# A change to a kernel

A Trainium2 kernel in raw Bass. Each change is traced through the code before it is run; then its result is given, and at the end why.

## The inputs

From the reference program:

~~~python
D_MODEL = 1024
BATCH = 1
SEQ = 1024
DEPTH = 1
N_MIXERS = 4
EPS = 1e-6
SB_HEADS = 16
SB_HEAD_DIM = D_MODEL // SB_HEADS
SB_WIDTH = SB_HEADS * SB_HEAD_DIM
SB_BLOCK = 128
HG_HEAD_DIM = 128
HG_WIDTH = D_MODEL
HG_HEADS = HG_WIDTH // HG_HEAD_DIM
HG_CHUNK = 64
M2_WIDTH = 2 * D_MODEL
M2_HEAD_DIM = 64
M2_HEADS = M2_WIDTH // M2_HEAD_DIM
M2_GROUPS = 8
M2_STATE = 128
M2_CONV = 4
M2_CHUNK = 128
M2_CONV_DIM = M2_WIDTH + 2 * M2_GROUPS * M2_STATE
M2_IN = M2_WIDTH + M2_CONV_DIM + M2_HEADS
RET_HEADS = 4
RET_QK_DIM = D_MODEL // RET_HEADS
RET_V_WIDTH = 2 * D_MODEL
RET_V_DIM = RET_V_WIDTH // RET_HEADS
RET_CHUNK = 128
RET_ROT_BASE = 10000.0
RET_IN = 2 * D_MODEL + 2 * RET_V_WIDTH
kernel_name = "hybrid_interleaved_sb_hgrn2_ssd_retention"
F32 = jnp.float32
_drawn_inputs = setup_inputs
def setup_inputs(seed: int = 0) -> dict:
    key = jax.random.key(seed)
    ks = jax.random.split(key, 24)
    nA, nB, nC, nD = (_layers_of(m) for m in range(N_MIXERS))
    def w(k, shape, fan_in):
        return jax.random.normal(k, shape, F32) * (fan_in ** -0.5)
    def gain(k, shape):
        return 1.0 + 0.02 * jax.random.normal(k, shape, F32)
    dt0 = jnp.exp(jax.random.uniform(ks[12], (nC, M2_HEADS), F32, math.log(1e-3), math.log(1e-1)))
    return {
        "x": jax.random.normal(ks[0], (BATCH, SEQ, D_MODEL), F32),
        "norm_g": gain(ks[1], (DEPTH, D_MODEL)),
        "sb_w_in": w(ks[2], (nA, D_MODEL, 4 * SB_WIDTH), D_MODEL),
        "sb_w_out": w(ks[3], (nA, SB_WIDTH, D_MODEL), SB_WIDTH),
        "hg_w_in": w(ks[4], (nB, D_MODEL, 4 * HG_WIDTH), D_MODEL),
        "hg_lb_logits": 0.5 * jax.random.normal(ks[5], (DEPTH, HG_WIDTH), F32),
        "hg_norm_g": gain(ks[6], (nB, HG_WIDTH)),
        "hg_w_out": w(ks[7], (nB, HG_WIDTH, D_MODEL), HG_WIDTH),
        "m2_w_in": w(ks[8], (nC, D_MODEL, M2_IN), D_MODEL),
        "m2_conv_w": w(ks[9], (nC, M2_CONV, M2_CONV_DIM), M2_CONV),
        "m2_conv_b": 0.02 * jax.random.normal(ks[10], (nC, M2_CONV_DIM), F32),
        "m2_dt_bias": dt0 + jnp.log(-jnp.expm1(-dt0)),
        "m2_a_log": jnp.log(jax.random.uniform(ks[13], (nC, M2_HEADS), F32, 1.0, 16.0)),
        "m2_d": gain(ks[14], (nC, M2_HEADS)),
        "m2_norm_g": gain(ks[15], (nC, M2_WIDTH)),
        "m2_w_out": w(ks[16], (nC, M2_WIDTH, D_MODEL), M2_WIDTH),
        "ret_w_in": w(ks[17], (nD, D_MODEL, RET_IN), D_MODEL),
        "ret_w_out": w(ks[18], (nD, RET_V_WIDTH, D_MODEL), RET_V_WIDTH),
        "final_g": gain(ks[19], (D_MODEL,)),
    }
def setup_inputs(seed=0):
    import zlib
    import numpy as np
    out = dict(_drawn_inputs(seed))
    spreads = {}
    factors = {'norm_g': 4.656, 'final_g': 2.838}
    for name, (base, spread) in spreads.items():
        noise = np.random.default_rng([zlib.crc32(name.encode()), seed]).standard_normal(out[name].shape)
        drawn = base * np.exp(spread * noise) if base else spread * noise
        out[name] = __import__('jax').numpy.asarray(drawn.astype(out[name].dtype))
    for name, factor in factors.items():
        out[name] = (out[name] * factor).astype(out[name].dtype)
    return out
~~~

## The kernel

This version passes the check below. Parts that the changes do not touch are left out, as marked.

~~~python
from contextlib import ExitStack
import concourse.bass as bass
from concourse import mybir
ALU = mybir.AluOpType
ACT = mybir.ActivationFunctionType
F32 = mybir.dt.float32
F32R = mybir.dt.float32r
U8 = mybir.dt.uint8
P = 128
D = 1024
S = 1024
HEADS = 16
HD = D // HEADS
PAIRS = HEADS // 2
KB = D // P
HALF = 512
GQ = HALF // P
SLOTS = 16
EPS = 1e-6
SCALE = HD ** -0.5
UNITS0 = 3
T_PER_PAIR, AV_PER_PAIR = 26, 24
# ... lines 23 to 36 left out
STEADY, LAST = plan(True), plan(False)
FIRST_SKIPS = 8
def t_base(p):
    if isinstance(p, int) and p == PAIRS:
        return t_base(PAIRS - 1) + T_PER_PAIR - 2
    return T_PER_PAIR * p + (2 - FIRST_SKIPS)
def av_base(p):
    return AV_PER_PAIR * p - FIRST_SKIPS
def is_last(p):
    return isinstance(p, int) and p == PAIRS - 1
def is_tail(p):
    return isinstance(p, int) and p == PAIRS
def is_first(p):
    return isinstance(p, int) and p == 0
def wait(eng, sem, value):
    if not isinstance(value, int) or value > 0:
        eng.wait_ge(sem, value)
def units_at(p, s):
    if isinstance(p, int) and (p == 0 and s < 4 or p == PAIRS and s >= 4):
        return []
    return (LAST if isinstance(p, int) and p >= PAIRS - 1 else STEADY)[s][1]
def av_at(p, s):
    if s > 0:
        return units_at(p, s - 1)
    return [] if is_first(p) else [(-1, -1, 1, 0, GQ - 1)]
def v_t_at(p, s):
    return None if isinstance(p, int) and p >= PAIRS - 1 else STEADY[s][0]
def proj_slots(p):
    return range(SLOTS // 2) if is_last(p) else range(SLOTS)
def proj_part(p, s):
    if is_last(p):
        return s // 4, 2 * (s % 4), 2 * (s % 4) + 1
    return (s % 4) // 2, 4 * (s % 2), 4 * (s % 2) + 3
def kind_of(p, s):
    return "g" if is_last(p) else "kvqg"[s // 4]
def evac_at(p, s):
    if s % 2 or is_tail(p) or (is_first(p) and s == 0):
        return None
    number = 2 * UNITS0 + 8 * p + s // 2 - 1
    if s == 0:
        return "g", 1, number
    if is_last(p):
        return ("g", s // 4 - 1, 2 * UNITS0 + 8 * p + s // 4 - 1) if s in (4, 8) else None
    return kind_of(p, s - 1), ((s - 1) % 4) // 2, number
def gate_at(p, s):
    evac = evac_at(p, s)
    if not evac or evac[0] != "g":
        return None
    return evac[1], 2 * p - 1 if s == 0 else 2 * p + evac[1]
PROLOGUE = (("k", 0), ("v", 0), ("k", 1), ("v", 1), ("q", 0), ("q", 1))
X_ACT = [(3, 0), (3, 1), (6, 0), (7, 0), (6, 1), (7, 1)]
X_DVE = [(0, 0), (1, 0), (2, 0), (0, 1), (1, 1), (2, 1), (4, 0), (5, 0), (4, 1), (5, 1)]
X_SCALED = {piece: (of, at + 1) for of, pieces in enumerate((X_DVE, X_ACT)) for at, piece in enumerate(pieces)}
XT_BEHIND = 3
WARM_UP = 34
BANKS = 5
LAST_TILE = 2 * KB - 1
PIECES = (slice(0, HALF // 2), slice(HALF // 2, HALF))
ACT_COLS = 344
LAST_PIECES = (slice(ACT_COLS, 684), slice(684, S))
def pieces_of(n):
    return PIECES if n == LAST_TILE else (slice(0, HALF),)
PARTIAL_TILES = 3
ORDER = [*range(PARTIAL_TILES, KB), *range(PARTIAL_TILES), *range(KB, 2 * KB)]
EARLY = [(n, b) for n in [*range(PARTIAL_TILES), *ORDER[:BANKS]] for b in range(PAIRS - 1)]
EARLY_BY_SLOT = {(PAIRS - 1, s): n for s, n in zip(range(8, 16), (7, 3, 2, 2, 4, 3, 4, 3))}
EARLY_BY_SLOT |= {(PAIRS, s): 4 for s in range(5)}
X_COUNT = [sum(ORDER[m] >= PARTIAL_TILES for m in range(at % 4, at + 1, 4)) for at in range(2 * KB)]
PARTIAL_SLOTS = (8, 11, 13)
WO_RING = 4
WO_BY_SLOT = {1: (0,), 2: (1,), 3: (2,), 4: (3,), 5: (4,), 6: (5,), 7: (6,), 9: (7,)}
LATE_LO = 8
WO_TAIL = {1: (8, 9), 2: (10,), 3: (11,), 4: (12, 13)}
WO_AFTER = (14, 15)
LATE_GATES = {1: 0, 10: 4, 11: 8}
def z_offset(i):
    return 2 * P if P * (i + 1) == HALF + P else 0
def stick_breaking_layer(nc, x, norm_g, w_in, w_out, final_g, out):
    o_hi_dram = nc.dram_tensor("o_hi_scratch", [PAIRS, P, S], F32).ap()
    o_lo_dram = nc.dram_tensor("o_lo_scratch", [PAIRS, P, S], F32).ap()
    with ExitStack() as ctx:
        def sb(name, shape, dt=F32):
            return ctx.enter_context(nc.sbuf_tensor(name, shape, dt))
        def ps(name, shape, dt=F32):
            return ctx.enter_context(nc.psum_tensor(name, shape, dt))
        def sem(name):
            return ctx.enter_context(nc.semaphore(name))
        hT = sb("hT", [P, 2, KB, S], F32R)
        arena = sb("arena", [P, 2, 4, 2 * S], F32R)
        w_raw = sb("w_raw", [P, 2, HALF])
        a_g = [sb("a_group0", [P, GQ, HALF]), sb("a_group1", [P, GQ, S])]
        aT = sb("aT", [P, 2, 2, HALF], F32R)
        aT_pad = sb("aT_pad", [P, 2, 2 * P], F32R)
        stage = sb("stage", [P, 2, HALF])
        gate = sb("gate", [P, S])
        oT = sb("oT", [P, S])
        o_split = sb("o_split", [P, 2, HALF], F32R)
        ident = sb("ident", [P, P])
        rest = sb("rest", [P, 2, S + 1])
        restart = sb("restart", [P, S], U8)
        g_col = sb("g_col", [P, KB])
        ssq = sb("ssq", [P, 2 * KB])
        rstd = sb("rstd", [P, KB])
        mean_sq = sb("mean_sq", [P, KB])
        newton = sb("newton", [P, KB])
        eps_col = sb("eps_col", [P, 1])
        with nc.sbuf_tensor("w_split", [P, 2, 2, KB, P], F32R) as w_split:
            pass
        wo_raw = sb("wo_raw", [P, WO_RING, HALF])
        x_blocks = ([a_g[1][:, b, :] for b in range(4)]
                    + [a_g[0][:, 2 * b:2 * b + 2, :].rearrange("p a n -> p (a n)") for b in range(2)]
                    + [rest[:, b, 0:S] for b in range(2)])
        def x_piece(b, part):
            return x_blocks[b][:, part * HALF:(part + 1) * HALF]
        def q_of(par, hh):
            return arena[:, par, 0, hh * S:(hh + 1) * S]
        def k_of(par, hh, swapped):
            return arena[:, par, 2 if swapped else 1, hh * S:(hh + 1) * S]
        def v_of(par):
            return arena[:, par, 3, :].rearrange("p (b x d) -> p b x d", b=KB, x=4)
        def w_out_of(half, hl):
            return arena[:, half, 2 * hl:2 * hl + 2, :].rearrange("p a (b n) -> p (a b) n", n=HALF)
        z_ps = [ps(f"z_ps{b}", [P, S]) for b in range(2)]
        t_ps = [ps(f"t_ps{b}", [P, HALF]) for b in range(2)]
        proj_ps = ps("proj_ps", [P, HALF])
        o_ps = ps("o_ps", [P, HALF])
        z_banks = [z[:, c:c + HALF] for z in z_ps for c in (0, HALF)]
        y_banks = [proj_ps] + z_banks
        x_loaded = [sem(f"x_loaded{b}") for b in range(KB)]
        g_loaded = sem("g_loaded")
        consts_ready = sem("consts_ready")
        restart_ready = sem("restart_ready")
# ... lines 169 to 178 left out
        w_hi = sem("w_hi")
        w_ready = sem("w_ready")
        proj_done = sem("proj_done")
# ... lines 182 to 187 left out
        z_ready = sem("z_ready")
# ... lines 189 to 203 left out
        wo_loaded = [sem(f"wo_loaded{b}") for b in range(WO_RING)]
        wo_hi = sem("wo_hi")
        wo_ready = sem("wo_ready")
# ... lines 207 to 218 left out
        out_ready = sem("out_ready")
        out_ready_act = sem("out_ready_act")
        last_rough = sem("last_rough")
        stored = [sem(f"stored{b}") for b in range(2)]
        table_loaded = sem("table_loaded")
        x_squared_dve = sem("x_squared_dve")
        block = ctx.enter_context(nc.Block())
        def wait_wo(eng, n):
            eng.wait_ge(wo_loaded[n % WO_RING], 16 * (n // WO_RING + 1))
            eng.wait_ge(z_ready, SLOTS * (PAIRS - 1 + n // KB))
        def wait_values(eng, n):
            if n % KB >= KB // 2:
                eng.wait_ge(av_done, AV_PER_PAIR * (PAIRS - 1 + n // KB))
        def wo_lo_part(engine, n):
            engine.tensor_tensor(w_out_of(n // KB, 1)[:, n % KB, :], wo_raw[:, n % WO_RING, :],
                                 w_out_of(n // KB, 0)[:, n % KB, :].bitcast(F32), ALU.subtract
                                 ).then_inc(wo_ready, 1)
        def home_of(n):
            return w_raw[:, n, :] if n < 2 else stage[:, n - 2, :]
        def squares_of(n, piece):
            column = n if piece == 0 else KB
            return ssq[:, column:column + 1]
        y_half = a_g[1][:, :, :].rearrange("p a (b n) -> p (a b) n", b=2)
        def y_of(n):
            return y_half[:, n, :] if n < KB else gate[:, (n % 2) * HALF:(n % 2 + 1) * HALF]
        def out_of(b):
            return [stage[:, 0, :], stage[:, 1, :]] if b % 2 else [oT[:, 0:HALF], oT[:, HALF:S]]
        last_out = stage[:, :, :].rearrange("p a n -> p (a n)")
        def split_of(p, half):
            if is_tail(p):
                cols = slice(half * HALF, (half + 1) * HALF)
                return hT[:, 0, PAIRS - 1, cols], hT[:, 1, PAIRS - 1, cols]
            return o_split[:, 0, :], o_split[:, 1, :]
        def load_x_block(eng, b):
            eng.dma_start(x_blocks[b], x[b * P:(b + 1) * P, :]).then_inc(x_loaded[b], 16)
        def over_pairs(eng, slot, last_slot=6):
            for s in range(SLOTS):
                slot(0, 0, s)
            with eng.Fori(0, (PAIRS - 2) // 2) as two:
                for odd in range(2):
                    for s in range(SLOTS):
                        slot(two * 2 + (1 + odd), 1 - odd, s)
            for s in range(SLOTS):
                slot(PAIRS - 1, 1, s)
            for s in range(last_slot + 1):
                slot(PAIRS, 0, s)
        @block.sync
        def _(sp):
            wo_v = w_out.rearrange("(b p) n -> b p n", p=P)
            def load_w(n, half, buf, columns):
                wait(sp, w_ready, n - 1)
                sp.dma_start(w_raw[:, buf, :], w_in[bass.ds(columns, 1), half, :, :]
                             .rearrange("a p n -> (a p) n")).then_inc(w_loaded[buf], 16)
            def swap_k(p, par):
                sp.wait_ge(qk_split, 4 * p + 2)
                wait(sp, z_ready, SLOTS * p - SLOTS)
                for hh in range(2):
                    for to in range(2):
                        sp.dma_start(k_of(par, hh, True)[HD * to:HD * to + HD, :].bitcast(F32),
                                     k_of(par, hh, False)[HD * (1 - to):HD * (1 - to) + HD, :].bitcast(F32)
                                     ).then_inc(k_swapped, 16)
# ... lines 280 to 289 left out
            swap_k(0, 0)
            def slot(p, par, s):
                if s % 4 < 2 and not (isinstance(p, int) and p >= PAIRS - 1):
                    m = s // 4
                    columns = p + (2 * KB + 1, 1, 3 * KB, KB + 2)[m]
                    load_w(2 * (UNITS0 + 1 + m) + 8 * p + s % 4, s % 4, s % 4, columns)
                if s in (3, 7) and not is_first(p) and not is_tail(p):
                    half = s // 4
                    sp.wait_ge(o_lo, 2 * p - 1 + half)
                    for dram, hl in ((o_hi_dram, 0), (o_lo_dram, 1)):
                        sp.dma_start(dram[bass.ds(p - 1, 1), :, half * HALF:(half + 1) * HALF]
                                     .rearrange("a p n -> (a p) n"),
                                     o_split[:, hl, :].bitcast(F32)).then_inc(o_stored, 16)
                if s == 5 and not (isinstance(p, int) and p >= PAIRS - 1):
                    swap_k(p + 1, 1 - par)
            for s in range(SLOTS):
                slot(0, 0, s)
            with sp.Fori(0, (PAIRS - 4) // 2) as two:
                for odd in range(2):
                    for s in range(SLOTS):
                        slot(two * 2 + (1 + odd), 1 - odd, s)
            for p in (PAIRS - 3, PAIRS - 2):
                for s in range(SLOTS):
                    if p == PAIRS - 2 and s in (12, 13):
                        n = 2 * UNITS0 + 8 * (PAIRS - 1) + s % 4
                        load_w(n, s % 4, s % 4, 3 * KB + PAIRS - 1)
                    else:
                        slot(p, p % 2, s)
            def load_wo(n):
                if n == 0:
                    sp.wait_ge(proj_done, 2 * UNITS0 + 8 * (PAIRS - 1))
                wait(sp, wo_ready, n - WO_RING + 1)
                sp.dma_start(wo_raw[:, n % WO_RING, :], wo_v[n % KB, :, (n // KB) * HALF:(n // KB + 1) * HALF]
                             ).then_inc(wo_loaded[n % WO_RING], 16)
            def load_o(half, b):
                cols = slice(half * HALF, (half + 1) * HALF)
                for dram, hl in ((o_hi_dram, 0), (o_lo_dram, 1)):
                    sp.dma_start(hT[:, hl, b, cols].bitcast(F32), dram[b, :, cols]).then_inc(o_loaded[half][b], 16)
            def load_xs(n):
                if n < 2:
                    sp.wait_ge(w_ready, 2 * UNITS0 + 2 + 8 * (PAIRS - 1))
                else:
                    sp.wait_ge(gate_ready, 2 * PAIRS - 3 + n)
                sp.dma_start(home_of(n), x[n * P:(n + 1) * P, 0:HALF]).then_inc(xs_loaded[n], 16)
            for n in range(WO_RING + 1):
                load_wo(n)
            slot(PAIRS - 1, 1, 3)
            load_wo(5)
            sp.wait_ge(proj_done, 2 * UNITS0 + 8 * (PAIRS - 1) + 1)
            sp.wait_ge(o_stored, 64 * (PAIRS - 2))
            for b in range(3):
                load_o(0, b)
            load_wo(6)
            for b in range(3, PAIRS - 2):
                load_o(0, b)
            sp.wait_ge(o_stored, 64 * (PAIRS - 2) + 32)
            load_o(0, PAIRS - 2)
            load_xs(0)
            load_wo(7)
            load_xs(1)
            slot(PAIRS - 1, 1, 7)
            sp.wait_ge(proj_done, 2 * UNITS0 + 8 * (PAIRS - 1) + 2)
            sp.wait_ge(o_stored, 64 * (PAIRS - 1))
            for b in range(PAIRS - 1):
                load_o(1, b)
                if b == 3:
                    load_xs(2)
            def load_x(n):
                wait(sp, y_sum, n - 3)
                if n == 0:
                    sp.wait_ge(t_done, t_base(PAIRS))
                if ORDER[n] < PARTIAL_TILES:
                    return
                b, nh = ORDER[n] % KB, ORDER[n] // KB
                sp.dma_start(a_g[0][:, n % 4, :], x[b * P:(b + 1) * P, nh * HALF:(nh + 1) * HALF]
                             ).then_inc(xr_loaded[n % 4], 16)
            for n in range(KB, KB + WO_RING):
                load_wo(n)
            sp.wait_ge(a_ready, SLOTS * PAIRS)
            sp.dma_start(rest[:, 1, 0:S], final_g.rearrange("(a n) -> a n", a=1).to_broadcast([P, S])
                         ).then_inc(fg_loaded, 16)
# ... lines 371 to 376 left out
            for piece, cols in enumerate(LAST_PIECES):
                sp.wait_ge(out_ready, KB + piece)
                sp.dma_start(out[S - P:S, cols], last_out[:, cols]).then_inc(stored[(KB - 1) % 2], 16)
        @block.tensor
        def _(pe):
            def project_pass(ring, bank, half, b, n):
                wl, hl = ((0, 0), (0, 1), (1, 0))[n]
                return nc.tensor.matmul(bank[:, :], w_split[:, ring, wl, b, :],
                                        hT[:, hl, b, half * HALF:(half + 1) * HALF],
                                        start=(b == 0 and n == 0), stop=(b == KB - 1 and n == 2))
            def project(ring, bank, half, b):
                for n in range(3):
                    mm = project_pass(ring, bank, half, b, n)
                return mm
            def transpose_v(t_index, t_bank, half_index, buf):
                pe.wait_ge(stage_ready, half_index + 1)
                wait(pe, t_lo, t_index - 1)
                for b in range(GQ):
                    last = nc.tensor.transpose(t_ps[t_bank][:, b * P:(b + 1) * P],
                                               stage[:, buf, b * P:(b + 1) * P], ident[:, :])
                last.then_inc(t_done, 1)
            def transpose_x(n):
                half, b = n // KB, n % KB
                wait(pe, xt_lo, n - 3)
                for i in range(4):
                    scaled, count = X_SCALED[4 * half + i, b // GQ]
                    pe.wait_ge((x_scaled, x_scaled_act)[scaled], count)
                    last = nc.tensor.transpose(z_banks[n % 4][:, i * P:(i + 1) * P],
                                               x_blocks[4 * half + i][:, b * P:(b + 1) * P], ident[:, :])
                last.then_inc(xt_done, 1)
# ... lines 407 to 431 left out
            for h, (kind, half) in enumerate(PROLOGUE):
                unit = "kvq".index(kind)
                wait(pe, stage_ready, h - 1)
                if h == 0:
                    mm = project_first()
# ... lines 437 to 449 left out
                if h == 1:
                    pe.wait_ge(w_ready, 2 * unit + 2)
                    for b in range(GQ, KB):
                        mm = project_pass(unit % 2, o_ps, half, b, 2)
                mm.then_inc(proj_done, 1)
                if h in (2, 4):
                    transpose_v(h // 2 - 1, h // 2 - 1, h - 1, 1)
            early = list(EARLY)
            def project_out(n, b, piece=0):
# ... lines 459 to 464 left out
                if n == 0 and partial or n == ORDER[0] and b == KB - 1 or n == KB:
                    pe.wait_ge(wo_ready, n // KB * KB + b + 1)
                if n in (0, GQ) and b < PAIRS - 1:
                    pe.wait_ge(o_loaded[n // GQ][b], 32)
                if n == ORDER[0] and b == PAIRS - 1:
                    pe.wait_ge(o_lo, 2 * PAIRS)
                if b == first:
                    if n == 0 and partial:
                        pe.wait_ge(stage_ready, 2 * UNITS0 + 8 * (PAIRS - 1) + 2)
                    elif partial or at == 0:
                        pe.wait_ge(partial_sum, n)
                    elif at < BANKS:
                        pe.wait_ge(beta_ready, SLOTS * PAIRS)
                    else:
                        pe.wait_ge(y_sum, at - BANKS + 1)
                bank = proj_ps if partial else y_banks[at % BANKS]
                for m, (ol, wl) in enumerate(((0, 0), (0, 1), (1, 0))):
                    mm = nc.tensor.matmul(bank[:, cols], hT[:, ol, b, tokens], w_out_of(nh, wl)[:, b, cols],
                                          start=(b == first and m == 0), stop=(b == last and m == 2))
                if partial and b == last:
                    mm.then_inc(partial_done, 1)
                return mm
            def scores(p, par, s):
                hh, i = s // 8, s % 8
                width = P * (i + 1)
                if s == 0:
                    pe.wait_ge(qk_split, 4 * p + (3 if is_first(p) else 4))
# ... lines 492 to 494 left out
                if is_first(p) and s == GQ:
                    pe.wait_ge(qk_split, 4)
                wait(pe, beta_ready, SLOTS * p + s - 1)
                z, q, first = z_ps[s % 2], q_of(par, hh)[:, i * P:(i + 1) * P], z_offset(i)
                for c in range(0, first + width, HALF):
                    c0, c1 = max(c, first), min(c + HALF, first + max(width, 2 * P))
                    for swapped in (False, True):
                        mm = nc.tensor.matmul(z[:, c0:c1], q, k_of(par, hh, swapped)[:, c0 - first:c1 - first],
                                              start=not swapped, stop=swapped)
                mm.then_inc(z_ready, 1)
            def project_part(p, s):
                half, b0, b1 = proj_part(p, s)
                unit = 0 if is_last(p) else s // 4
                if half == 0:
                    pe.wait_ge(w_ready, 2 * UNITS0 + 8 * p + 2 * unit + b0 // 4 + 1)
                if b0 == 0:
                    pe.wait_ge(stage_ready, 2 * UNITS0 + 8 * p + 2 * unit + half - (is_first(p) and s == 0))
                for b in range(b0, b1 + 1):
                    mm = project((UNITS0 + unit) % 2, proj_ps, half, b)
                if b1 == KB - 1:
                    mm.then_inc(proj_done, 1)
            def slot(p, par, s):
                if not is_tail(p):
                    for block in {0: (s, s + 1), 1: ()}.get(s % 8, (s,)):
                        scores(p, par, block)
                if v_t_at(p, s) is not None:
                    t = v_t_at(p, s)
                    transpose_v(t_base(p) + t, t % 2, 2 * UNITS0 + 8 * p + 2 + (s == 8), int(s == 8))
                if not is_tail(p) and s in proj_slots(p):
                    project_part(p, s)
                if isinstance(p, int):
                    for _ in range(EARLY_BY_SLOT.get((p, s), 0)):
                        project_out(*early.pop(0))
                for t, av, ahh, grp, j in av_at(p, s):
                    apar = 1 - par if s < 5 else par
                    pe.wait_ge(t_lo, t_base(p) + t + 1)
                    if j == 0:
                        group = {1: -1, 5: 0, 9: 1, 13: 2}[s]
                        wait(pe, o_summed, 4 * p + group)
                    rel = max(0, j - GQ * grp)
                    for hl in range(2):
                        if rel == GQ - 1:
                            c, moving = HALF - 2 * P, aT_pad[:, hl, :]
                        else:
                            c = rel * P
                            moving = aT[:, av % 2, hl, c:HALF]
                        mm = nc.tensor.matmul(o_ps[:, c:HALF], v_of(apar)[:, j, 2 * ahh:2 * ahh + 2, :]
                                              .rearrange("p x d -> p (x d)"), moving,
                                              start=(j == 0 and hl == 0),
                                              stop=(j == GQ * (grp + 1) - 1 and hl == 1))
                    mm.then_inc(av_done, 1)
                for t, av, thh, grp, j in units_at(p, s):
                    wait(pe, t_lo, t_base(p) + t - 1)
                    if j == 0:
                        pe.wait_ge(a_ready, SLOTS * p + (0 if s < 4 else 4 * (s // 4)))
                    for i2 in range(max(0, j - GQ * grp), GQ):
                        last = nc.tensor.transpose(t_ps[t % 2][:, i2 * P:(i2 + 1) * P],
                                                   a_g[grp][:, i2, j * P:(j + 1) * P], ident[:, :])
                    last.then_inc(t_done, 1)
# ... lines 554 to 556 left out
            for n in ORDER:
                for piece in range(len(pieces_of(n))):
                    for b in range(PAIRS - 1 if n in [*ORDER[:BANKS], *range(PARTIAL_TILES)] else 0, KB):
                        mm = project_out(n, b, piece)
                    mm.then_inc(y_done, 1)
        @block.scalar
        def _(act):
# ... lines 564 to 568 left out
            def root(cols, ready, count):
                act.wait_ge(ready, count)
                nc.scalar.activation(rstd[:, cols], ssq[:, cols], ACT.Abs_reciprocal_sqrt, scale=1.0 / D,
                                     bias=eps_col[:, :]).then_inc(root_ready, 1)
            nc.scalar.activation(newton[:, 0:1], eps_col[:, :], ACT.Abs_reciprocal_sqrt).then_inc(table_loaded, 1)
            def square_x(n, b):
                act.wait_ge(x_loaded[b], 16)
                wait(act, x_squared, n)
                nc.scalar.activation(oT[:, :], x_blocks[b], ACT.Square,
                                     accum_out=ssq[:, b:b + 1]).then_inc(x_squared, 1)
            def hi_x(n):
                half, b = n // KB, n % KB
                act.wait_ge(xt_done, n + 1)
                nc.scalar.activation(hT[:, 0, b, half * HALF:(half + 1) * HALF], z_banks[n % 4][:, :],
                                     ACT.Copy, scale=g_col[:, b:b + 1]).then_inc(xt_hi, 1)
            square_x(0, 0)
            square_x(1, 2)
            act.wait_ge(x_squared_dve, 2)
            root(slice(0, 4), x_squared, 2)
            def scale_x(pieces):
                for b, part in pieces:
                    nc.scalar.activation(x_piece(b, part), x_piece(b, part), ACT.Copy, scale=rstd[:, b:b + 1]
                                         ).then_inc(x_scaled_act, 1)
# ... lines 592 to 602 left out
            def v_hi(par, half, t_index, t_bank):
                act.wait_ge(t_done, t_index + 1)
                nc.scalar.activation(v_of(par)[:, GQ * half:GQ * half + GQ, 0:4:3, :],
                                     t_ps[t_bank][:, :].rearrange("p (b x d) -> p b x d", b=GQ, x=2),
                                     ACT.Copy).then_inc(t_hi, 1)
            def to_stage(bank, h, buf):
                act.wait_ge(proj_done, h + 1)
                nc.scalar.activation(stage[:, buf, :], bank[:, :], ACT.Copy).then_inc(stage_ready, 1)
            for h, (kind, half) in enumerate(PROLOGUE):
                if h in (2, 4):
# ... lines 613 to 623 left out
            def heads_hi(kind, par, half):
                cols = slice(half * HALF, (half + 1) * HALF)
                for hh in range(2):
                    rows = slice(HD * hh, HD * hh + HD)
                    to = q_of(par, hh) if kind == "q" else k_of(par, hh, False)
                    last = nc.scalar.activation(to[rows, cols], stage[rows, half, :], ACT.Copy)
                last.then_inc(qk_hi, 1)
            def split_hi_w(ring, part, unit):
                act.wait_ge(proj_done, 2 * unit - 2)
                act.wait_ge(w_loaded[part], 16 * unit + 16)
                nc.scalar.activation(w_split[:, ring, 0, 4 * part:4 * part + 4, :],
                                     w_raw[:, part, :].rearrange("p (b n) -> p b n", b=4), ACT.Copy
                                     ).then_inc(w_hi, 1)
            act.wait_ge(w_hi, 2 * UNITS0 + 2)
            def slot(p, par, s):
                evac = evac_at(p, s)
# ... lines 640 to 655 left out
                if gate_at(p, s):
                    half, number = gate_at(p, s)
                    act.wait_ge(stage_ready, evac[2] + 1)
                    wait(act, o_gated, number - 1)
                    nc.scalar.activation(gate[:, half * HALF:(half + 1) * HALF], stage[:, half, :],
                                         ACT.Sigmoid).then_inc(gate_sig, 1)
                if s % 4 == 1 and av_at(p, s - 1) and (not is_tail(p) or s < 9):
                    _, av, ohh, grp, _ = av_at(p, s - 1)[-1]
                    act.wait_ge(av_done, av_base(p) + av + 1)
                    if ohh == 0:
                        wait(act, o_lo, 2 * p - 1 + grp)
                    rows = slice(HD * ohh, HD * ohh + HD)
                    other = slice(HD - HD * ohh, 2 * HD - HD * ohh)
                    nc.scalar.activation(oT[rows, grp * HALF:(grp + 1) * HALF], o_ps[other, :],
                                         ACT.Copy).then_inc(o_shift, 1)
                for t, av, _, grp, j in (units_at(p, s - 1) if s else av_at(p, 0)):
                    rel = max(0, j - GQ * grp)
                    act.wait_ge(t_done, t_base(p) + t + 1)
                    wait(act, av_done, av_base(p) + av - 1)
                    to = aT_pad[:, 0, P:2 * P] if rel == GQ - 1 else aT[:, av % 2, 0, rel * P:HALF]
                    nc.scalar.activation(to, t_ps[t % 2][:, rel * P:HALF], ACT.Copy).then_inc(t_hi, 1)
                if s in (2, 6) and not is_first(p):
                    half = s // 4
                    act.wait_ge(o_gated, 2 * p - 1 + half)
                    if not is_tail(p):
                        wait(act, o_stored, 64 * (p - 1) + 32 * half)
                    nc.scalar.activation(split_of(p, half)[0], oT[:, half * HALF:(half + 1) * HALF],
                                         ACT.Copy).then_inc(o_hi, 1)
                if is_tail(p):
                    return
                hh, i = s // 8, s % 8
                width, grp, first = P * (i + 1), i // GQ, z_offset(i)
                act.wait_ge(z_ready, SLOTS * p + s + 1)
                wait(act, a_ready, SLOTS * p + s - 1)
                nc.scalar.activation(rest[:, s % 2, S - width:S], z_ps[s % 2][:, first:first + width], ACT.Sigmoid,
                                     scale=-SCALE).then_inc(rest_ready, 1)
                nc.scalar.activation(a_g[grp][:, i % GQ, 0:width], z_ps[s % 2][:, first:first + width], ACT.Sigmoid,
                                     scale=SCALE).then_inc(beta_ready, 1)
                if v_t_at(p, s) is not None:
                    t = v_t_at(p, s)
                    v_hi(1 - par, s // 8, t_base(p) + t, t % 2)
                if s % 4 in (1, 2) and not is_last(p):
                    split_hi_w((UNITS0 + 1 + s // 4) % 2, s % 4 - 1, UNITS0 + 4 * p + s // 4 + 1)
                if is_last(p):
                    for n in WO_BY_SLOT.get(s, ()):
                        wait_wo(act, n)
                        nc.scalar.activation(w_out_of(0, 0)[:, n, :], wo_raw[:, n % WO_RING, :], ACT.Copy
                                             ).then_inc(wo_hi, 1)
            over_pairs(act, slot)
            for at, n in enumerate(ORDER):
                for piece, cols in enumerate(pieces_of(n)):
                    act.wait_ge(y_sum, at + piece + 1)
                    wait(act, y_squared, at + piece)
                    nc.scalar.activation(rest[:, 0, cols], y_of(n)[:, cols], ACT.Square,
                                         accum_out=squares_of(n, piece)).then_inc(y_squared, 1)
                if n >= KB:
                    b = n - KB
# ... lines 713 to 738 left out
        def _(dve):
            def split_hi_w(ring, part):
                nc.vector.tensor_copy(w_split[:, ring, 0, 4 * part:4 * part + 4, :],
                                      w_raw[:, part, :].rearrange("p (b n) -> p b n", b=4)).then_inc(w_hi, 1)
# ... lines 743 to 756 left out
            def square_x(n, b):
                dve.wait_ge(x_loaded[b], 16)
                wait(dve, x_squared_dve, n)
                nc.vector.tensor_tensor_reduce(gate[:, :], x_blocks[b], x_blocks[b], 1.0, 0.0, ALU.mult, ALU.add,
                                               ssq[:, b:b + 1]).then_inc(x_squared_dve, 1)
            def scale_x(pieces):
                for b, part in pieces:
                    nc.vector.tensor_scalar(x_piece(b, part), x_piece(b, part), rstd[:, b:b + 1], None,
                                            ALU.mult).then_inc(x_scaled, 1)
            def lo_x(n):
                half, b = n // KB, n % KB
                cols = slice(half * HALF, (half + 1) * HALF)
                dve.wait_ge(xt_hi, n + 1)
                nc.vector.scalar_tensor_tensor(hT[:, 1, b, cols], z_banks[n % 4][:, :], g_col[:, b:b + 1],
                                               hT[:, 0, b, cols].bitcast(F32), ALU.mult, ALU.subtract
                                               ).then_inc(xt_lo, 1)
            def next_w(n):
                dve.wait_ge(w_loaded[n % 2], 16 * (n // 2 + 1))
                split_hi_w((n // 2) % 2, n % 2)
# ... lines 776 to 797 left out
            def heads_hi(kind, par, half, h, buf):
                dve.wait_ge(stage_ready, h + 1)
                cols = slice(half * HALF, (half + 1) * HALF)
                for hh in range(2):
                    rows = slice(HD * hh, HD * hh + HD)
                    to = q_of(par, hh) if kind == "q" else k_of(par, hh, False)
                    last = nc.vector.tensor_copy(to[rows, cols], stage[rows, buf, :])
                last.then_inc(qk_hi, 1)
# ... lines 806 to 815 left out
            def v_lo(par, half, t_index, t_bank):
                dve.wait_ge(t_hi, t_index + 1)
                blocks = slice(GQ * half, GQ * half + GQ)
                nc.vector.tensor_tensor(v_of(par)[:, blocks, 1:3, :],
                                        t_ps[t_bank][:, :].rearrange("p (b x d) -> p b x d", b=GQ, x=2),
                                        v_of(par)[:, blocks, 0:4:3, :].bitcast(F32), ALU.subtract
                                        ).then_inc(t_lo, 1)
# ... lines 823 to 827 left out
            for h, (kind, half) in enumerate(PROLOGUE):
                if h in (2, 4, 5):
                    heads_hi(kind, 0, half, h, h % 2)
                    heads_lo(kind, 0, half, h % 2, {2: 2, 4: 3, 5: 4}[h])
                if h in (3, 5):
                    v_lo(0, h // 2 - 1, h // 2 - 1, h // 2 - 1)
                if h in (2, 3):
                    dve.wait_ge(proj_done, h + 1)
                    next_w(2 * h)
                    next_w(2 * h + 1)
            def wo_hi_part(n):
                wait_wo(dve, n)
                nc.vector.tensor_copy(w_out_of(n // KB, 0)[:, n % KB, :], wo_raw[:, n % WO_RING, :]).then_inc(wo_hi, 1)
            def gate_product(half, number):
                dve.wait_ge(gate_sig, number + 1)
                cols = slice(half * HALF, (half + 1) * HALF)
                nc.vector.tensor_tensor(gate[:, cols], stage[:, half, :], gate[:, cols], ALU.mult
                                        ).then_inc(gate_ready, 1)
            def out_lo(p, half):
                dve.wait_ge(o_hi, 2 * p - 1 + half)
                hi, lo = split_of(p, half)
                nc.vector.tensor_tensor(lo, oT[:, half * HALF:(half + 1) * HALF], hi.bitcast(F32),
                                        ALU.subtract).then_inc(o_lo, 1)
            def heads_out(p, s):
                if s % 4 == 1 and av_at(p, s - 1) and (not is_tail(p) or s < 9):
                    _, _, ohh, grp, _ = av_at(p, s - 1)[-1]
                    group = {1: -1, 5: 0, 9: 1, 13: 2}[s]
# ... lines 855 to 868 left out
            def slot(p, par, s):
                if is_last(p):
                    heads_out(p, s)
                evac = evac_at(p, s)
                if evac:
                    kind, half, h = evac
                    if kind in "kq":
                        heads_lo(kind, 1 - par, half, half, 4 * p + 5 + half + (2 if kind == "q" else 0))
                if gate_at(p, s) and not is_last(p):
                    gate_product(*gate_at(p, s))
                if not is_last(p):
                    heads_out(p, s)
                if s in (2, 6) and not is_first(p) and not (is_last(p) and s == 6):
                    out_lo(p, s // 4)
                if is_tail(p):
                    for n in WO_TAIL.get(s, ()):
                        wo_hi_part(n)
                    return
                width = P * (s % 8 + 1)
                span = rest[:, s % 2, S - 1:(S - 1 - width if width < S else None):-1]
                if is_first(p) and s == 0:
                    dve.wait_ge(restart_ready, 1)
                dve.wait_ge(rest_ready, SLOTS * p + s + 1)
                nc.vector.tensor_tensor_scan(span, span, restart[:, S - 1:(S - 1 - width if width < S else None):-1],
                                             0.0, ALU.mult, ALU.max).then_inc(scan_done, 1)
                if v_t_at(p, s) is not None:
                    t = v_t_at(p, s)
                    v_lo(1 - par, s // 8, t_base(p) + t, t % 2)
                if is_last(p) and s == LATE_LO:
                    out_lo(p, 1)
                if is_last(p) and s in LATE_GATES:
                    gate_product(*gate_at(p, LATE_GATES[s]))
                if is_last(p):
                    for n in WO_BY_SLOT.get(s, ()):
                        dve.wait_ge(wo_hi, n + 1)
                        wait_values(dve, n)
                        wo_lo_part(nc.vector, n)
                if is_last(p) and s in PARTIAL_SLOTS:
                    n = PARTIAL_SLOTS.index(s)
                    dve.wait_ge(partial_done, n + 1)
                    dve.wait_ge(xs_loaded[n], 16)
                    nc.vector.tensor_tensor(home_of(n), proj_ps[:, :], home_of(n), ALU.add
                                            ).then_inc(partial_sum, 1)
            over_pairs(dve, slot)
            def weigh(b, half, cols=slice(0, HALF), whole=True):
                mm = nc.vector.tensor_tensor(out_of(b)[half][:, cols], y_of(b + KB * half)[:, cols],
                                             rest[:, 1, half * HALF + cols.start:half * HALF + cols.stop], ALU.mult)
                if whole:
                    mm.then_inc(y_weighted, 1)
            for at, n in enumerate(ORDER):
                b = n % KB
                if at < len(WO_AFTER):
                    wo_hi_part(WO_AFTER[at])
                if n >= KB:
                    if b == 0:
                        dve.wait_ge(fg_loaded, 16)
                    wait(dve, stored[b % 2], 32 * (b // 2))
                    dve.wait_ge(y_sum, at)
                    weigh(b, 0)
# ... lines 928 to 935 left out
                if n >= KB:
                    wait(dve, y_squared, n - 1)
                for piece, cols in enumerate(pieces_of(n)):
                    dve.wait_ge(y_done, at + piece + 1)
# ... lines 940 to 975 left out
        def _(pool):
# ... lines 977 to 984 left out
            def lo_w(n, ring, part):
                pool.wait_ge(w_hi, n + 1)
                to = w_split[:, ring, :, 4 * part:4 * part + 4, :]
                nc.gpsimd.tensor_tensor(to[:, 1], w_raw[:, part, :].rearrange("p (b n) -> p b n", b=4),
                                        to[:, 0].bitcast(F32), ALU.subtract).then_inc(w_ready, 1)
# ... lines 990 to 993 left out
            def wo_lo_late(n):
                pool.wait_ge(wo_hi, n + 1)
                wait_values(pool, n)
                wo_lo_part(nc.gpsimd, n)
            def slot(p, par, s):
                if s in (1, 5) and not is_first(p):
                    half = s // 4
                    pool.wait_ge(o_summed, 4 * p - 1 + half)
                    pool.wait_ge(gate_ready, 2 * p - 1 + half)
                    cols = slice(half * HALF, (half + 1) * HALF)
                    nc.gpsimd.tensor_tensor(oT[:, cols], oT[:, cols], gate[:, cols], ALU.mult
                                            ).then_inc(o_gated, 1)
                if is_tail(p):
                    for n in WO_TAIL.get(s, ()):
                        if n < KB + KB // 2:
                            wo_lo_late(n)
                    return
                i = s % 8
                width = P * (i + 1)
                a = a_g[i // GQ][:, i % GQ, 0:width]
                if is_first(p) and s == 0:
                    pool.wait_ge(consts_ready, 2)
                pool.wait_ge(beta_ready, SLOTS * p + s + 1)
                pool.wait_ge(scan_done, SLOTS * p + s + 1)
                nc.gpsimd.tensor_tensor(a, a, rest[:, s % 2, S + 1 - width:S + 1], ALU.mult
                                        ).then_inc(a_ready, 1)
                if s % 2 and not is_last(p):
                    part = s % 4 // 2
                    lo_w(2 * (UNITS0 + 4 * p + s // 4 + 1) + part, (UNITS0 + 1 + s // 4) % 2, part)
            over_pairs(pool, slot)
            for n in range(KB + KB // 2, 2 * KB):
                wo_lo_late(n)
def kernel(**inputs):
    import numpy as _np
    import concourse.bacc as _bacc
    from concourse.bass_utils import run_bass_kernel_spmd as _run
    nc = _bacc.Bacc("TRN2", target_bir_lowering=False, num_devices=1)
    arrays = {
        "x": inputs["x"].reshape(S, D),
        "norm_g": inputs["norm_g"].reshape(KB, P).T,
        "w_in": inputs["sb_w_in"].reshape(2, GQ, P, 4 * KB, P).transpose(3, 0, 2, 1, 4)
                                 .reshape(4 * KB, 2, P, HALF),
        "w_out": inputs["sb_w_out"].reshape(D, D),
        "final_g": inputs["final_g"].reshape(D),
    }
    arrays = {name: _np.ascontiguousarray(a) for name, a in arrays.items()}
    aps = {name: nc.dram_tensor(name, a.shape, F32, kind="ExternalInput").ap() for name, a in arrays.items()}
    out = nc.dram_tensor("out", [S, D], F32, kind="ExternalOutput").ap()
# ... lines 1042 to 1045 left out
~~~

## The check

Each version is built for the chip and then run in the instruction-level simulator with its race detector on. The run must end, and the outputs must be finite and agree with the reference within bounds. A version can fail by a data race, a semaphore race, a deadlock, NaN or inf, wrong values, a read of memory that it has not written, or a refusal by the build. The simulator fills memory that was never written with NaN and refuses most reads of bytes that still belong to an earlier tile. The race detector takes semaphore waits and drains, with what follows from them, as order. Queue order serves between TensorE's matmuls and transposes, except in the row-tile case below; on another engine it does not order a compute instruction's write after an earlier compute instruction's read, whatever the distance. It also counts as data races, when nothing orders them, two engines on one PSUM bank and 32-partition quadrant, reads included; two matmuls from different row tiles of one tiling mode into one bank and quadrant; and two Pool instructions in which different Q7 cores both read or both write the same 16 partitions, the cores being counted from each operand's start partition. A wait on an engine's compute instruction covers its earlier compute instructions. Most reads of SBUF or PSUM bytes last written under another tensor's name are refused, padding included.

## Change 1, to the kernel above

~~~diff
--- before.py
+++ after.py
@@ -104,11 +104,17 @@
 X_COUNT = [sum(ORDER[m] >= PARTIAL_TILES for m in range(at % 4, at + 1, 4)) for at in range(2 * KB)]
 PARTIAL_SLOTS = (8, 11, 13)
 WO_RING = 4
-WO_BY_SLOT = {1: (0,), 2: (1,), 3: (2,), 4: (3,), 5: (4,), 6: (5,), 7: (6,), 9: (7,)}
+WO_EARLY = 2
+WO_HI_EARLY, WO_LO_EARLY = {12: 0, 14: 1}, {13: 0, 15: 1}
+WO_BY_SLOT = {1: (2,), 2: (3,), 3: (4,), 4: (5,), 7: (6,), 9: (7,)}
 LATE_LO = 8
 WO_TAIL = {1: (8, 9), 2: (10,), 3: (11,), 4: (12, 13)}
 WO_AFTER = (14, 15)
 LATE_GATES = {1: 0, 10: 4, 11: 8}
+def wo_at(p, s, early):
+    if is_last(p):
+        return WO_BY_SLOT.get(s, ())
+    return (early[s],) if isinstance(p, int) and p == PAIRS - 2 and s in early else ()
 def z_offset(i):
     return 2 * P if P * (i + 1) == HALF + P else 0
 def stick_breaking_layer(nc, x, norm_g, w_in, w_out, final_g, out):
@@ -143,6 +149,9 @@
         with nc.sbuf_tensor("w_split", [P, 2, 2, KB, P], F32R) as w_split:
             pass
         wo_raw = sb("wo_raw", [P, WO_RING, HALF])
+        wo_first = sb("wo_first", [P, WO_EARLY, HALF])
+        def raw_of(n):
+            return wo_first[:, n, :] if n < WO_EARLY else wo_raw[:, n % WO_RING, :]
         x_blocks = ([a_g[1][:, b, :] for b in range(4)]
                     + [a_g[0][:, 2 * b:2 * b + 2, :].rearrange("p a n -> p (a n)") for b in range(2)]
                     + [rest[:, b, 0:S] for b in range(2)])
@@ -225,12 +234,15 @@
         block = ctx.enter_context(nc.Block())
         def wait_wo(eng, n):
             eng.wait_ge(wo_loaded[n % WO_RING], 16 * (n // WO_RING + 1))
-            eng.wait_ge(z_ready, SLOTS * (PAIRS - 1 + n // KB))
+            if n < WO_EARLY:
+                eng.wait_ge(z_ready, SLOTS * (PAIRS - 2) + SLOTS // 2)
+            else:
+                eng.wait_ge(z_ready, SLOTS * (PAIRS - 1 + n // KB))
         def wait_values(eng, n):
             if n % KB >= KB // 2:
                 eng.wait_ge(av_done, AV_PER_PAIR * (PAIRS - 1 + n // KB))
         def wo_lo_part(engine, n):
-            engine.tensor_tensor(w_out_of(n // KB, 1)[:, n % KB, :], wo_raw[:, n % WO_RING, :],
+            engine.tensor_tensor(w_out_of(n // KB, 1)[:, n % KB, :], raw_of(n),
                                  w_out_of(n // KB, 0)[:, n % KB, :].bitcast(F32), ALU.subtract
                                  ).then_inc(wo_ready, 1)
         def home_of(n):
@@ -254,12 +266,13 @@
         def over_pairs(eng, slot, last_slot=6):
             for s in range(SLOTS):
                 slot(0, 0, s)
-            with eng.Fori(0, (PAIRS - 2) // 2) as two:
+            with eng.Fori(0, (PAIRS - 4) // 2) as two:
                 for odd in range(2):
                     for s in range(SLOTS):
                         slot(two * 2 + (1 + odd), 1 - odd, s)
-            for s in range(SLOTS):
-                slot(PAIRS - 1, 1, s)
+            for p in (PAIRS - 3, PAIRS - 2, PAIRS - 1):
+                for s in range(SLOTS):
+                    slot(p, p % 2, s)
             for s in range(last_slot + 1):
                 slot(PAIRS, 0, s)
         @block.sync
@@ -302,6 +315,13 @@
                                      o_split[:, hl, :].bitcast(F32)).then_inc(o_stored, 16)
                 if s == 5 and not (isinstance(p, int) and p >= PAIRS - 1):
                     swap_k(p + 1, 1 - par)
+            def load_wo(n):
+                if n == WO_EARLY:
+                    sp.wait_ge(proj_done, 2 * UNITS0 + 8 * (PAIRS - 1))
+                if n >= WO_EARLY + WO_RING:
+                    sp.wait_ge(wo_ready, n - WO_RING + 1)
+                sp.dma_start(raw_of(n), wo_v[n % KB, :, (n // KB) * HALF:(n // KB + 1) * HALF]
+                             ).then_inc(wo_loaded[n % WO_RING], 16)
             for s in range(SLOTS):
                 slot(0, 0, s)
             with sp.Fori(0, (PAIRS - 4) // 2) as two:
@@ -315,12 +335,9 @@
                         load_w(n, s % 4, s % 4, 3 * KB + PAIRS - 1)
                     else:
                         slot(p, p % 2, s)
-            def load_wo(n):
-                if n == 0:
-                    sp.wait_ge(proj_done, 2 * UNITS0 + 8 * (PAIRS - 1))
-                wait(sp, wo_ready, n - WO_RING + 1)
-                sp.dma_start(wo_raw[:, n % WO_RING, :], wo_v[n % KB, :, (n // KB) * HALF:(n // KB + 1) * HALF]
-                             ).then_inc(wo_loaded[n % WO_RING], 16)
+                    if p == PAIRS - 2 and s == 5:
+                        for n in range(WO_EARLY):
+                            load_wo(n)
             def load_o(half, b):
                 cols = slice(half * HALF, (half + 1) * HALF)
                 for dram, hl in ((o_hi_dram, 0), (o_lo_dram, 1)):
@@ -331,21 +348,19 @@
                 else:
                     sp.wait_ge(gate_ready, 2 * PAIRS - 3 + n)
                 sp.dma_start(home_of(n), x[n * P:(n + 1) * P, 0:HALF]).then_inc(xs_loaded[n], 16)
-            for n in range(WO_RING + 1):
+            for n in range(WO_EARLY, WO_EARLY + WO_RING + 1):
                 load_wo(n)
             slot(PAIRS - 1, 1, 3)
-            load_wo(5)
+            load_wo(7)
             sp.wait_ge(proj_done, 2 * UNITS0 + 8 * (PAIRS - 1) + 1)
             sp.wait_ge(o_stored, 64 * (PAIRS - 2))
             for b in range(3):
                 load_o(0, b)
-            load_wo(6)
             for b in range(3, PAIRS - 2):
                 load_o(0, b)
             sp.wait_ge(o_stored, 64 * (PAIRS - 2) + 32)
             load_o(0, PAIRS - 2)
             load_xs(0)
-            load_wo(7)
             load_xs(1)
             slot(PAIRS - 1, 1, 7)
             sp.wait_ge(proj_done, 2 * UNITS0 + 8 * (PAIRS - 1) + 2)
@@ -696,11 +711,10 @@
                     v_hi(1 - par, s // 8, t_base(p) + t, t % 2)
                 if s % 4 in (1, 2) and not is_last(p):
                     split_hi_w((UNITS0 + 1 + s // 4) % 2, s % 4 - 1, UNITS0 + 4 * p + s // 4 + 1)
-                if is_last(p):
-                    for n in WO_BY_SLOT.get(s, ()):
-                        wait_wo(act, n)
-                        nc.scalar.activation(w_out_of(0, 0)[:, n, :], wo_raw[:, n % WO_RING, :], ACT.Copy
-                                             ).then_inc(wo_hi, 1)
+                for n in wo_at(p, s, WO_HI_EARLY):
+                    wait_wo(act, n)
+                    nc.scalar.activation(w_out_of(0, 0)[:, n, :], raw_of(n), ACT.Copy
+                                         ).then_inc(wo_hi, 1)
             over_pairs(act, slot)
             for at, n in enumerate(ORDER):
                 for piece, cols in enumerate(pieces_of(n)):
@@ -837,7 +851,7 @@
                     next_w(2 * h + 1)
             def wo_hi_part(n):
                 wait_wo(dve, n)
-                nc.vector.tensor_copy(w_out_of(n // KB, 0)[:, n % KB, :], wo_raw[:, n % WO_RING, :]).then_inc(wo_hi, 1)
+                nc.vector.tensor_copy(w_out_of(n // KB, 0)[:, n % KB, :], raw_of(n)).then_inc(wo_hi, 1)
             def gate_product(half, number):
                 dve.wait_ge(gate_sig, number + 1)
                 cols = slice(half * HALF, (half + 1) * HALF)
@@ -898,11 +912,10 @@
                     out_lo(p, 1)
                 if is_last(p) and s in LATE_GATES:
                     gate_product(*gate_at(p, LATE_GATES[s]))
-                if is_last(p):
-                    for n in WO_BY_SLOT.get(s, ()):
-                        dve.wait_ge(wo_hi, n + 1)
-                        wait_values(dve, n)
-                        wo_lo_part(nc.vector, n)
+                for n in wo_at(p, s, WO_LO_EARLY):
+                    dve.wait_ge(wo_hi, n + 1)
+                    wait_values(dve, n)
+                    wo_lo_part(nc.vector, n)
                 if is_last(p) and s in PARTIAL_SLOTS:
                     n = PARTIAL_SLOTS.index(s)
                     dve.wait_ge(partial_done, n + 1)
@@ -1027,7 +1040,7 @@
     import numpy as _np
     import concourse.bacc as _bacc
     from concourse.bass_utils import run_bass_kernel_spmd as _run
-    nc = _bacc.Bacc("TRN2", target_bir_lowering=False, num_devices=1)
+    nc = _bacc.Bacc("TRN2", target_bir_lowering=False, num_devices=1, dynamic_dma_scratch_size=8192)
     arrays = {
         "x": inputs["x"].reshape(S, D),
         "norm_g": inputs["norm_g"].reshape(KB, P).T,
~~~

### Trace

1. Hunks in order.
- Constants: `WO_EARLY = 2`, maps `WO_HI_EARLY`/`WO_LO_EARLY`, a shifted `WO_BY_SLOT`, and `wo_at`.
- SBUF: `wo_first` [P, 2, HALF], allocated after `wo_raw`; `raw_of(n)` chooses between them.
- `wait_wo`: `z_ready` 104 for n < 2. `wo_lo_part`: reads `raw_of(n)`.
- `over_pairs`: Fori of 2 trips instead of 3, then pairs 5, 6, 7 unrolled.
- SP: `load_wo` moved up, with changed waits; loads 0 and 1 issued after slot 5 of pair 6; loads 2 to 6 after pair 6; load 7 after slot 3 of pair 7.
- ACT and DVE: w_out splits go through `wo_at`/`raw_of`.
- Build: `dynamic_dma_scratch_size=8192`.

2. `over_pairs`. Before: p = 1..6 in the loop, then 7. Now two = 0, 1 gives p = 1, 2, 3, 4, then 5, 6, 7 with par 1, 0, 1. The old loop gave p=5 par 1 and p=6 par 0. The pairs and parities are the same; only `isinstance(p, int)` changes. `units_at`, `v_t_at` and `is_last` treat 5 and 6 as steady. On PE, `EARLY_BY_SLOT` has only keys 7 and 8. This closes.

3. Which tiles are split early: 0..7 once each? ACT: 12→0, 14→1 in pair 6, then 2, 3, 4, 5, 6, 7 are needed in pair 7. The new map is `{1: (2,), 2: (3,), 3: (4,), 4: (5,), 7: (6,), 9: (7,)}`, so all are present. DVE follows at 13, 15 and the same pair 7 slots, in the same order.

4. Destination in `arena`. `w_out_of(0, 0)[:, 0:2]` is `arena[:, 0, 0, 0:1024]`, i.e. `q_of(0, 0)`; `w_out_of(0, 1)[:, 0:2]` is `arena[:, 0, 2, 0:1024]`, i.e. `k_of(0, 0, True)`. Pair 6 has par 0. Are they still needed? hh = 0 is used by scores s = 0..7; each increments `z_ready`, which is 96 + 8 = 104 afterwards. The wait is `SLOTS * (PAIRS - 2) + SLOTS // 2` = 104. The Trainium skill (TensorE) states that matmuls complete in program order, so 104 covers all eight. Pair 7's q and k go to par 1. DVE's lo follows ACT through `wo_hi`. The destination is ordered.

5. Source addresses: where does `wo_first` lie? The code is
`with nc.sbuf_tensor("w_split", [P, 2, 2, KB, P], F32R) as w_split: pass`
followed by `wo_raw = sb("wo_raw", ...)` and now `wo_first = sb("wo_first", ...)`. The `with` releases w_split's 2·2·8·128·4 = 16384 bytes at once, so the next tensors take its place while `w_split` stays in use. `wo_raw` is 4·512·4 = 8192 bytes, exactly ring 0. `wo_first` is 2·512·4 = 4096 bytes, so it falls on bytes 8192..12287, which are `w_split[:, 1, 0, :, :]`: the hi half of ring 1. Tile 0 covers blocks 0..3 (part 0), tile 1 blocks 4..7 (part 1).

6. Does the old code fit that layout? Its `load_wo(0)` waited `proj_done` 6 + 56 = 62, the end of pair 6's projections. Pair 6's last unit g uses ring (3+3)%2 = 0; pair 7's only unit uses ring (3+0)%2 = 1. So ring 0 is dead at 62 and ring 1 is not. That wait is precisely what overlaying `wo_raw` on ring 0 requires. The overlay is deliberate, and `wo_first` extends it onto a live ring.

7. Space. Persistent tensors: hT 65536, arena 65536, w_raw 4096, a_g 24576, aT 8192, aT_pad 2048, stage, gate, oT, o_split 16384, ident 512, rest 8200, restart 1024, small columns 196: 196300 bytes. With w_split 212684, below about 212,800. With wo_raw + wo_first instead, 208588. Both fit, even before the scratch is cut. No build refusal follows from space. The new tensor did not get fresh room: it lies inside w_split's released range.

8. Who uses ring 1 hi around the early load? Pair 6, units k, v, q, g use rings 1, 0, 1, 0. SP issues `load_wo(0)` and `load_wo(1)` after slot 5, where `swap_k(7, 1)` waits `qk_split` 30 and `z_ready` 96. Neither new load has a wait of its own: n = 0, 1 miss both `if` lines of `load_wo`. `qk_split` 30 says k of pair 7 has been split, so the k projections' reads of ring 1 are over. The next unit is q: ACT at s = 5 runs `split_hi_w((UNITS0 + 1 + 1) % 2 = 1, 0, 29)`, writing `w_split[:, 1, 0, 0:4]`, and at s = 6 part 1. Pool at s = 5 and 7 reads those hi parts in `lo_w`, and PE reads ring 1 in slots 8 to 11.

9. Is DMA 0 ordered with ACT's s = 5 write? ACT waits `proj_done` 2·29 − 2 = 56 and `w_loaded[0]` 16·29 + 16 = 480. `w_loaded[0]` is raised by SP's slot 4 load, issued before `load_wo(0)`; it says nothing about the later DMA. ACT waits for `wo_loaded[0]` only at s = 12. In the other direction SP has no wait on `w_hi` or `w_ready` between slot 5 and these loads. So the DMA write into `wo_first[:, 0, :]` and ACT's write into `w_split[:, 1, 0, 0:4]` hit the same 2048 bytes per partition unordered. The same holds for part 1, and for Pool's and PE's reads. Landing late, the DMA destroys q weights; landing early, ACT at s = 12 reads q or g weight bytes as `wo_first`.

10. A second look at that ring: at s = 13 and 14 of pair 6 ACT writes ring (3+1+3)%2 = 1 again, for pair 7's g, again over `wo_first`. Tile 0's hi is read at s = 12 by ACT, but DVE's lo read of tile 0 comes at s = 13 and tile 1's reads at 14 and 15. These also collide.

11. Semaphores. `wo_loaded[1]` serves loads 1 and 5. Load 5 now follows only `proj_done` 62. PE's slot 15 projection follows `beta_ready` 110 (ACT slot 13) and `stage_ready` 61 (start of ACT slot 14), while ACT's wait for tile 1 is at the end of slot 14. Nothing printed orders that wait before load 5's increments. The Trainium skill (DMA) warns that two DMAs in flight on one semaphore can meet a wait early. This is a second, later fault, unless something else orders them. For load 4, `beta_ready` 110 follows ACT's slot 12 wait, which orders it.

12. Remaining ring checks: load 6 waits `wo_ready` 3 (tile 2 consumed, slot 2 of wo_raw), load 7 waits 4, load 8 waits 5; all fit. Omitted parts of heads_lo, heads_out and plan do not affect the overlap.

13. Weighing. The overlap of `wo_first` with ring 1 of `w_split` is met first, in pair 6 around slot 5, on every schedule. Its first shape is an unordered pair of writes, DMA against ScalarE; misnamed reads or wrong values would come after. The shared `wo_loaded[1]` is met later, near slot 14. The forecast is a data race.

Verdict before the run: it fails with a data race (chance of passing: 4 in 100).

### Result

The version failed with a data race.

~~~text
RaceCondition: Single-core race (core 0)
WRITE(w_split) without proper synchronization with prior op WRITE(wo_first) that updates wo_loaded0 to 16, but this WRITE only waited on wo_loaded0 >= 0. The prior op is SDMA packets on HWDGE queue of SP (qSPDynamicHW) engines 0,1,2,3,4,5,6,7,8,9,10,11,12,13,14,15 (#117 on engine 0).
Prior Instruction I-363 :  SP DMACopy out=[dt.float32@wo_first_set:[[1024, 128], [1, 512]]] in=[dt.float32@w_out_set:[[1024, 128], [1, 512]]] queue=qSPDynamicHW mode=Copy oob_is_err=True cce_op=AluOpType.bypass single_packet=False ant_dge_precooked=True  update:S[wo_loaded0]+=16
Current Instruction I-5674 : ACT Activation wait:S[w_loaded0]>=480 out=[dt.float32r@w_split_set+2048:[[4096, 128], [1, 512]]] in=[dt.float32@w_raw_set:[[1024, 128], [1, 512]], 0, 1, 0] func=ActivationFunctionType.Copy  update:S[w_hi]++1
~~~

## Trying a fix

Steps 5 and 9 found it: the DMA raising `wo_loaded0` to 16 writes `wo_first` unordered with ACT's `w_split` write, which waits only `w_loaded0` 480. `wo_first` needs bytes outside `w_split`; step 11's shared `wo_loaded[1]` gets `wo_hi` 2 before reuse.

~~~diff
--- before.py
+++ after.py
@@ -107,5 +107,5 @@
 WO_EARLY = 2
 WO_HI_EARLY, WO_LO_EARLY = {12: 0, 14: 1}, {13: 0, 15: 1}
-WO_BY_SLOT = {1: (2,), 2: (3,), 3: (4,), 4: (5,), 7: (6,), 9: (7,)}
+WO_BY_SLOT = {1: (2,), 2: (3,), 5: (4,), 6: (5,), 7: (6,), 9: (7,)}
 LATE_LO = 8
 WO_TAIL = {1: (8, 9), 2: (10,), 3: (11,), 4: (12, 13)}
@@ -147,8 +147,8 @@
         newton = sb("newton", [P, KB])
         eps_col = sb("eps_col", [P, 1])
+        wo_first = sb("wo_first", [P, WO_EARLY, HALF])
         with nc.sbuf_tensor("w_split", [P, 2, 2, KB, P], F32R) as w_split:
             pass
         wo_raw = sb("wo_raw", [P, WO_RING, HALF])
-        wo_first = sb("wo_first", [P, WO_EARLY, HALF])
         def raw_of(n):
             return wo_first[:, n, :] if n < WO_EARLY else wo_raw[:, n % WO_RING, :]
@@ -319,4 +319,5 @@
                 if n == WO_EARLY:
                     sp.wait_ge(proj_done, 2 * UNITS0 + 8 * (PAIRS - 1))
+                    sp.wait_ge(wo_hi, WO_EARLY)
                 if n >= WO_EARLY + WO_RING:
                     sp.wait_ge(wo_ready, n - WO_RING + 1)
~~~

Allocated first, `wo_first` lies outside `w_split`; the 216780-byte peak fits with the 8192-byte scratch. `wo_hi` 2 puts loads 4 and 5 after the early waits. A hidden deadlock is likely too: at slot 3 DVE would wait `av_done` 168 for tile 4, while PE's slot 4 needs `t_lo` that DVE likely supplies at slot 4. Tiles 4 and 5 therefore return to slots 5 and 6. Unseen lines and padding remain the risk. Chance of passing: 85 in 100.

The patched version passed the check.

The run confirms that the three hunks together pass; the patched version was not run on a chip. The words "waits only `w_loaded0` 480" leave out ACT's wait for `proj_done` 56, which does not order the two writes either. Separate bytes for `wo_first` cure the overlap. No run tested the `wo_hi` wait or the slot changes alone. That wait also holds loads 2 and 3, whose semaphores the early tiles do not use. Tiles 4 and 5 give up their earlier slots for a deadlock guessed from left-out lines.

## Why change 1 failed

The deciding rule comes from the check's race order: a write and any other unordered access to the same bytes from another engine or a DMA are a race, whatever tensor names they use. The code gives the placement, since `pass` ends the allocation of `w_split` while its users go on.

Before the change, `wo_raw` ended with ring 0, and `load_wo(0)` waited `proj_done` 62, after that ring's last use. The new tensor had neither protection.

A chip would be harmed (not run): a late DMA destroys the q weights, and an early one loses the w_out tile.

The trace in hindsight. The forecast was right. Step 5 decided it by placing `wo_first` on ring 1, and step 9 named the pair. Step 9's "q or g weight bytes" is wrong about g: pair 6's g uses ring 0, and ACT writes pair 7's g into ring 1 at s = 13, after its read at s = 12.

Step 11's "This is a second, later fault" goes too far: the failing run stopped at the earlier overlap, and the patched version adds the `wo_hi` wait together with the other hunks. The order it found missing was argued with parts of `slot` and `plan` left out.

Step 3 checked that tiles 0 to 7 are all split, but not whether DVE's `av_done` 168 wait for tile 4 at slot 3 can be met. With lines of `heads_out` left out, that stays open: the patched version moves the tile, so no run tested it.

To carry over. When a tensor is added after one whose space is released but still used, add up the byte offsets to see which part of the old tensor it covers, and check that waits keep the two apart: the new tensor's first write behind the part's earlier uses, and the part's next write, if there is one, behind the new tensor's last read.
